# A change to a kernel

A Trainium2 kernel in raw Bass. Each change is traced through the code before it is run; then its result is given, and at the end why.

## The inputs

From the reference program:

~~~python
D_MODEL = 1024
BATCH = 1
SEQ = 512
DEPTH = 1
MIX_WIDTH = D_MODEL
ATTN_WIDTH = MIX_WIDTH // 2
SSM_WIDTH = MIX_WIDTH - ATTN_WIDTH
HEAD_DIM = 64
N_HEADS = ATTN_WIDTH // HEAD_DIM
DILATED_BRANCHES = ((128, 1), (512, 4), (2048, 16))
BLOCK = 128
SSM_GROUP = 16
N_SSM_GROUPS = SSM_WIDTH // SSM_GROUP
STATE_DIM = 64
D_FF = 2816
IN_WIDTH = 3 * ATTN_WIDTH + SSM_WIDTH
NORM_EPS = 1e-6
DT_MIN = 1e-3
DT_MAX = 1e-1
DEPTH_2 = 2
D_MIX = D_MODEL
D_POOL = D_MIX // 2
D_HGRN = D_MIX - D_POOL
POOL_WINDOWS = (2, 4, 8, 16)
N_POOL_GROUPS = len(POOL_WINDOWS)
POOL_GROUP_DIM = D_POOL // N_POOL_GROUPS
HGRN_HEADS = 4
HGRN_HEAD_DIM = D_HGRN // HGRN_HEADS
CHUNK = 64
D_IN = D_POOL + 4 * D_HGRN
D_FF_2 = ((8 * D_MODEL // 3 + 127) // 128) * 128
ALPHA = (2.0 * DEPTH_2) ** 0.25
BETA = (8.0 * DEPTH_2) ** -0.25
LN_EPS = 1e-5
RMS_EPS = 1e-6
_drawn_inputs = setup_inputs
def setup_inputs(seed=0):
    out = dict(first_inputs(seed))
    for name, value in second_inputs(seed + 1).items():
        if name != "x":
            out[name + "_2"] = value
    return out
def setup_inputs(seed=0):
    import zlib
    import numpy as np
    out = dict(_drawn_inputs(seed))
    spreads = {}
    factors = {'a_re': 64.0,
     'b_glu': 8.0,
     'ffn2_post_g': 3.235,
     'pool_scale_2': 8.0,
     'hgrn_norm_g_2': 24.543,
     'b_re': 2.845,
     'b_im': 2.882,
     'c_re': 2.846,
     'c_im': 2.725}
    for name, (base, spread) in spreads.items():
        noise = np.random.default_rng([zlib.crc32(name.encode()), seed]).standard_normal(out[name].shape)
        drawn = base * np.exp(spread * noise) if base else spread * noise
        out[name] = __import__('jax').numpy.asarray(drawn.astype(out[name].dtype))
    for name, factor in factors.items():
        out[name] = (out[name] * factor).astype(out[name].dtype)
    return out
~~~

## The kernel

This version passes the check below. Parts that the changes do not touch are left out, as marked.

~~~python
import math
import concourse.bass as bass
from concourse import mybir
P = 128
T = 512
D = 1024
KD = D // P
NF = 2816 // P
F32 = mybir.dt.float32
F32R = mybir.dt.float32r
U8 = mybir.dt.uint8
ALU = mybir.AluOpType
ACT = mybir.ActivationFunctionType
AX_X = mybir.AxisListType.X
MUL, ADD, SUB = ALU.mult, ALU.add, ALU.subtract
# ... lines 16 to 36 left out
PAIRED = ("a0", "b0", "a1", "b1")
N_PAIRS = (NF // 2 - 1) * 4
HALF = T // 2
KEPT = 4
# ... lines 41 to 45 left out
START = {}
# ... lines 47 to 53 left out
    START[_name] = _at
# ... lines 55 to 57 left out
def stream_plan():
    plan = []
    def groups(name, cols):
        for k in range(KD):
            plan.extend((n, k, c) for n, c in zip(name, cols))
    def halves(name, between=lambda: None):
        plan.extend((name, k, c) for c in range(4) for k in range(4))
        between()
        plan.extend((name, 4 + k, c) for c in range(4) for k in range(4))
# ... lines 67 to 72 stand in the diff
    ffn_in("f1_in", "f1_in", NF)
    rows("f1_out", NF, KD)
    for cols in ((12, 13, 14, 15), (8, 9, 10, 11), (0, 1, 4, 5), (2, 3, 6, 7)):
        groups(("mix_in",) * 4, cols)
    halves("mix_out", lambda: rows("glu", 4, 4))
    ffn_in("f2_in", "f2_in", NF)
# ... lines 79 to 92 stand in the diff
    plan = []
    for l in range(2):
        for n in (1, 2):
            for j in range(2, NF, 2):
                for k in range(4):
                    for kk, jj in ((k, j + 1), (k + 4, j + 1), (k, j), (k + 4, j)):
                        plan.extend((f"{m}{n}_{l}", kk, jj) for m in ("gate", "up"))
    return plan
class Tally:
    def then_inc(self, *a):
        return self
# ... lines 104 to 119 left out
    def done(self, name, *keys, empties=()):
        n = self.count[name] = self.count.get(name, 0) + 1
        if self.counting:
            for key in keys:
                assert key not in self.value, key
                self.value[key] = (name, n)
            for use in empties:
                self.emptied.setdefault(use, []).append((name, n))
        return self.sem(name), 1
    def at(self, key):
        if self.counting:
            return None, 0
        name, n = self.value[key]
        return self.sem(name), n
# ... lines 134 to 139 left out
class Banks:
# ... lines 141 to 143 left out
        self.before = {}
# ... lines 145 to 156 left out
    def let_go(self, use):
        self.held.discard(self.of[use])
def build(nc, x_d, w_d, pair_d, cst_d, s5_d, att_d, msk_d, out_d):
    n_units = w_d.shape[0]
    S = Steps(nc)
    B = Banks()
    top = [1152]
    def at(name, shape, dt, offset=None):
        size = math.prod(shape[1:]) * (1 if dt == U8 else 4)
        if offset is None:
            offset = top[0]
            top[0] += (size + 31) // 32 * 32
        return nc.alloc_sbuf_tensor_at(name, list(shape), dt, offset=offset)
# ... lines 170 to 199 left out
    cb = at("cb", [P, 4, T], F32)
# ... lines 201 to 222 left out
    Al, o_al = ar("Al", [P, NF, T], F32R)
    Af, _ = ar("Af", [P, NF, T], F32, o_al)
    Ah, o_ah = ar("Ah", [P, NF, T], F32R)
    Y, _ = ar("Y", [P, KD, T], F32)
    o_t = o_ah + KEPT * T * 4
    TF, _ = ar("TF", [P, 2, 4, 4, HALF], F32R, o_t)
# ... lines 229 to 231 left out
    praw = [ar(f"praw{i}", [P, 16, P], F32, o)[0] for i, o in enumerate(raw_at)]
# ... lines 233 to 238 left out
    PT, _ = ar("PT", [P, 4, T], F32)
# ... lines 240 to 245 left out
    XS, _ = ar("XS", [P, 64, 2, 16], F32)
# ... lines 247 to 256 left out
    FT, _ = ar("FT", [P, 4, T], F32)
    TT, _ = ar("TT", [P, 4 * T], F32)
# ... lines 259 to 263 left out
    PA, _ = ar("PA", [P, 2, 16 + T], F32)
# ... lines 265 to 268 left out
    def bank(use):
        return bank_t[B.of.get(use, 0)]
# ... lines 271 to 274 left out
    def f32(ap):
        return ap.bitcast(F32)
    landed = [S.sem(f"weights{i}") for i in range(NS)]
    pair_in = [S.sem(f"pairs{i}") for i in range(4)]
# ... lines 279 to 290 left out
    def pair_slots(v):
        li, s = divmod(v, N_PAIRS)
        q = START[PAIRED[li]] // 16 % 2
        return (2, q, 3, 1 - q)[s % 4], (2, q, 1 - q)[s % 3]
    def row_done(st, k):
        return ("x", "f2", k) if st == "a0" else ("X", BEFORE[st], k)
    def pair_landings(v):
        return sum(pair_slots(i)[0] == pair_slots(v)[0] for i in range(v + 1))
    def tensor_program(pe):
        pos = [0]
        def tile(n=1):
            u, t = divmod(pos[0], 8)
            while u in BLANK:
                pos[0] += 8
                u, t = divmod(pos[0], 8)
            if pos[0] == 0:
                pe.wait_ge(*S.at("first lo"))
            if pos[0] == 4 or u and t == 0:
                pe.wait_ge(*S.at(("lo", u)))
            pos[0] += n
            ends = (("unit", u),) if t + n == 8 else ()
            h = u % NS
            return whi[:, h, t * P:(t + n) * P], wlo[:, h, t * P:(t + n) * P], ends
        def open_bank(use, hold=False):
            B.take(use, hold) if S.counting else None
            for sem, n in S.empty(B.before[use]):
                pe.wait_ge(sem, n)
            return bank(use)
# ... lines 319 to 321 left out
        def mm3(b, sh, sl, mh, ml, start, stop, keys):
            pe.matmul(b, sh, mh, start=start, stop=False)
            pe.matmul(b, sl, mh, start=False, stop=False)
            signal(pe.matmul(b, sh, ml, start=False, stop=stop), keys)
        def gemm_group(use, fresh, keys=(), mid=None, idle=0, moving=(Hh, Hl), keep=False):
            mh, ml = moving
            B.take((use, 0), True), B.take((use, 1), True), B.take((use, 2), True), B.take((use, 3), True)
            bs = [bank((use, i)) for i in range(4)]
            tiles = [None] * 4
            keep_on(open_bank((use, 0)), idle)
            for i in range(4):
                hi, lo, ends = tiles[i] = tile()
# ... lines 334 to 341 left out
            for i in range(4):
                hi, lo, ends = tiles[i]
# ... lines 344 to 346 left out
            for k in range(1, KD):
                last = k == KD - 1
                if fresh and k < FIRST:
                    pe.wait_ge(*S.at(("Hh", fresh, k)))
                    for i in range(4):
                        hi, lo, ends = tiles[i] = tile()
# ... lines 353 to 355 left out
                    for i in range(4):
                        hi, lo, ends = tiles[i]
                        signal(pe.matmul(bs[i][:, :], hi, ml[:, k, :], start=False, stop=False), ends)
                else:
# ... lines 360 to 362 left out
                    for i in range(4):
                        hi, lo, ends = tile()
# ... lines 365 to 371 left out
        def gemm_tokens(use, toks, fresh, mid, idle=0, moving=(Hh, Hl)):
            mh, ml = moving
            B.take((use, 0), True), B.take((use, 1), True), B.take((use, 2), True), B.take((use, 3), True)
            bs = [bank((use, i)) for i in range(4)]
            keep_on(open_bank((use, 0)), idle)
            for k in range(KD):
                hi, lo, ends = tile(4)
# ... lines 379 to 394 left out
        def row(use, nk, mh, ml, hk, lk, fresh, keys=(), mid=None):
            b = open_bank(use, True)
            for k in range(nk):
                hi, lo, ends = tile()
# ... lines 399 to 406 left out
        def half_rows(st, hk, lk, mid=None):
            mh, ml = hi_lo.get(st, (Hh, Hl))
            for nb in range(4):
                b = open_bank((st, "row", nb), True)
                for k in range(4):
                    hi, lo, ends = tile()
# ... lines 413 to 418 left out
        def rest_rows(st, hk, lk, mid=None):
            mh, ml = hi_lo.get(st, (Hh, Hl))
            for nb in range(4):
                b = bank((st, "row", nb))
                for k in range(4, 8):
                    hi, lo, ends = tile()
# ... lines 425 to 441 left out
        def col_sums(src, b, first, keys, perm=False):
# ... lines 443 to 463 left out
        def rms_mid(st, perm=False):
# ... lines 465 to 470 left out
        def pair_group(st, j):
            v0 = PAIRED.index(st) * N_PAIRS + (j - 2) * 2
            use = (st, j)
            half = [slice(0, HALF), slice(HALF, T)]
            for k in range(4):
                v = v0 + k
                raw, hi = pair_slots(v)
# ... lines 478 to 499 left out
            for i in range(7):
                B.let_go((use, i))
        def ffn(st, rms, idle):
            if st in PAIRED:
# ... lines 504 to 510 left out
        def bank_squares(st, k):
            if 0 < k < KD - 1 and S.counting:
                B.take((st, "square", k))
        def out_rms(st, rows):
            for nb in rows:
                bank_squares(st, nb)
            post_norm(st)
        def post_norm(st):
# ... lines 519 to 526 stand in the diff
        def out_ln(st, nk, rows):
            for nb in rows(ln_mid(st, nk)):
                late = nk == KD
                if nb == 3 + late:
                    for k in range(4 + late):
# ... lines 532 to 535 left out
            if last:
                for k in range(LAST, KD):
                    B.take((st, "centred", k), True)
            def centred(k, part):
                b = bank((st, "centred", k))
                if part == 0:
                    for sem, n in S.empty(B.before[(st, "centred", k)]):
# ... lines 543 to 583 left out
        def mixer_1():
# ... lines 585 to 678 left out
            def gelu(pair):
                bs = [open_bank(("gelu", 2 * pair + e)) for e in range(2)]
# ... lines 681 to 708 left out
        def mixer_2(st):
# ... lines 710 to 800 left out
            for g in range(4):
                b = open_bank((st, "pool", g))
                hi, lo, ends = tile(5 if g == 3 else 1)
# ... lines 804 to 841 left out
    def scalar_program(act):
        next_hi = [0]
        def hi_to(tile, end=n_units - 1):
            while next_hi[0] <= min(tile // 8 + AHEAD, end):
                hi(next_hi[0])
        def hi(u):
# ... lines 848 to 851 left out
            act.activation(whi[:, u % NS, :], wraw[:, u % NS, :], ACT.Copy).then_inc(*S.done("weights_hi", ("hi", u)))
        def pair_hi(v):
            raw, hi_slot = pair_slots(v)
            s = v % N_PAIRS
            u0 = START[PAIRED[v // N_PAIRS]] // 8
            act.wait_ge(pair_in[raw], 16 * pair_landings(v))
            if s == 0:
                act.wait_ge(*S.at(row_done(PAIRED[v // N_PAIRS], KD - 1)))
            elif s < 3:
                act.wait_ge(*S.at(("unit", u0 + 2 * s - 1)))
            else:
# ... lines 863 to 868 stand in the diff
        def table(func):
            act.activation(epsc[:, 3:4], epsc[:, 0:1], func)
        def split_hi(st, k, src, scale=1.0):
            act.activation(hi_lo.get(st, (Hh, Hl))[0][:, k, :], src, ACT.Copy, scale=scale).then_inc(
                *S.done("moving_hi", ("Hh", st, k)))
# ... lines 874 to 894 left out
        def rms_mid(st, k, n=4):
# ... lines 896 to 899 left out
            if k == KD - 1:
# ... lines 901 to 905 left out
                act.activation(Rb[:, :], bank((st, "rms"))[:, :], ACT.Copy).then_inc(
                    *S.done("scales", ("Rb", st), empties=[(st, "rms")]))
        def scale_x(st):
            for k in range(KD):
                act.wait_ge(*S.at(("Hl", st, k)))
                act.activation(X[:, k, :], X[:, k, :], ACT.Copy, scale=ALPHA).then_inc(
                    *S.done("scales", ("X scaled", st, k)))
        def ffn(st, rms, arena_free, side=None, tmp_free=()):
            for j in range(0, NF, 2):
# ... lines 915 to 925 left out
                for i in range(2):
# ... lines 927 to 930 left out
                    else:
                        if j:
                            act.wait_ge(*S.at(("product", st, j - 2 + i)))
# ... lines 934 to 940 left out
                for i in range(2):
                    act.wait_ge(*S.at(("product", st, j + i)))
                    act.activation(Ah[:, j + i, :], tmp[2 + i][:, :], ACT.Copy).then_inc(
# ... lines 944 to 946 left out
        def ffn_pairs(st, arena_free, tmp_free):
            p = START[st]
            u0 = p // 8
            v0 = PAIRED.index(st) * N_PAIRS
            for k in range(KD):
                hi_to(p + 4 * k + 3, u0 + 3)
            for k in range(4):
                act.wait_ge(*S.at(("T sums", st, k)))
                act.activation(TF[:, 0, :, k, :], Tf[:, :, k, :], ACT.Copy).then_inc(*S.done("moving_hi", ("TF hi", st, k)))
# ... lines 956 to 962 left out
            pair_hi(v0 + 2)
            for key in arena_free:
                act.wait_ge(*S.at(key))
            for i in range(2):
                act.wait_ge(*S.at(("product", st, i)))
                act.activation(Ah[:, i, :], tmp[2 + i], ACT.Copy).then_inc(*S.done("moving_hi", ("Ah", st, i)))
            for j in range(2, NF, 2):
                for k in range(4):
                    s = 2 * (j - 2) + k
                    if 0 < s < N_PAIRS - 2:
                        pair_hi(v0 + s + 2)
                    elif s >= N_PAIRS - 2:
                        hi(u0 + 4 + s - N_PAIRS + 2)
                    if k == 0 and j > 2:
                        silu_pair(st, j - 2)
                    if j == 2:
                        scale_rows(st, 2 * k)
                        scale_rows(st, 2 * k + 1)
# ... lines 981 to 991 stand in the diff
            act.activation(X[:, k, :], X[:, k, :], ACT.Copy, scale=ALPHA).then_inc(
                *S.done("scales", ("X scaled", st, k)))
        def silu_pair(st, j):
            act.wait_ge(*S.at(("blocks", st, j)))
            act.activation(cb[:, :, 0:HALF], cb[:, :, 0:HALF], ACT.Silu).then_inc(*S.done("silu", ("silu", st, j)))
        def split_a(st, j):
            act.wait_ge(*S.at(("product", st, j)))
            act.activation(Ah[:, j, :], Af[:, j, :], ACT.Copy).then_inc(*S.done("moving_hi", ("Ah", st, j)))
        def late_a(st):
# ... lines 1001 to 1008 stand in the diff
            for sem, n in S.empty(B.before.get((st, "square", k))):
                act.wait_ge(sem, n)
            act.activation(bank((st, "square", k))[:, :], src, ACT.Square).then_inc(
                *S.done("squares", ("square", st, k)))
        def out_rms(st, nk, ends, y_free, before):
            for nb in range(KD):
                if st == "f1" and nb == TURN:
                    for q in range(1, 8, 2):
                        hi_to(ends[nb - 1] + 2 * q + 4)
                        turn_w(q)
                hi_to(ends[nb] - 1)
                row = bank((st, "row", nb))[:, :]
                act.wait_ge(*S.at(("full", (st, "row", nb))))
                if nb == KD - 1:
                    table(ACT.Sqrt)
                    act.wait_ge(*S.at(("full", (before, "cols"))))
                    act.activation(sq[:, :], row, ACT.Square).then_inc(*S.done("squares", ("sq", (st, "post"))))
# ... lines 1026 to 1028 left out
                act.activation(Y[:, nb, :], row, ACT.Copy).then_inc(
                    *S.done("rows_out", ("Y", st, nb), empties=[(st, "row", nb)]))
# ... lines 1031 to 1052 left out
        def out_ln(st, nk, ends, then, li, acc_free, used):
            late = nk == KD
            for nb in range(KD):
                if nb == 3 + late:
# ... lines 1057 to 1061 left out
                    act.activation(MUb[:, :], bank((st, "mu"))[:, :], ACT.Copy).then_inc(
# ... lines 1063 to 1085 left out
            for k in range(KD):
# ... lines 1087 to 1095 left out
                if k == 0 and not then:
                    act.wait_ge(*S.at(("full", (st, "second scale"))))
                    act.activation(Rb[:, :], bank((st, "second scale"))[:, :], ACT.Copy).then_inc(
# ... lines 1099 to 1129 left out
        def mixer_1():
# ... lines 1131 to 1252 left out
            ends = [p + 32 + 4 * (nb + 1) if nb < 4 else p + 48 + KD * (nb - 3) for nb in range(KD)]
            out_rms("m1o", KD, ends, [("Hl", "m1o", 7), ("full", ("glu", 3))], "m1")
            post_norm("m1o", "f2", "g_f2pre", "recurrence")
        def mixer_2(l, st, arena_free, before):
# ... lines 1257 to 1261 left out
            for h in range(4):
                b = bank(((st, "f"), h))
                act.activation(FT[:, h, :], b[:, :], ACT.Sigmoid).then_inc(*S.done("silu", ("FT raw", st, h)))
# ... lines 1265 to 1270 left out
            for h in range(4):
                act.activation(QP[:, h, :], bank(((st, "q"), h))[:, :], ACT.Copy, scale=P ** -0.5).then_inc(
# ... lines 1273 to 1276 left out
            for m in range(4):
                act.activation(V2[:, m, :], bank(((st, "v"), m))[:, :], ACT.Copy).then_inc(
# ... lines 1279 to 1283 left out
            for g in range(4):
                act.activation(U3[:, g, 16:16 + T], bank(((st, "u"), g))[:, :], ACT.Copy).then_inc(
                    *S.done("rows_out", ("U3", st, g), empties=[((st, "u"), g)]))
            def far(n):
                for h in range(4):
# ... lines 1289 to 1296 left out
                    ins.then_inc(*S.done("rows_out", ("far", st, n, h), empties=[use]))
            def outputs(h):
                use = (st, "outputs", h)
                act.wait_ge(*S.at(("full", use)))
                act.activation(Oh[:, h, :], bank(use)[:, :], ACT.Copy).then_inc(*S.done("rows_out", ("Oh raw", st, h)))
# ... lines 1302 to 1309 left out
            def pooled_split(g):
# ... lines 1311 to 1313 left out
                act.activation(Ph[:, g, :], tmp[g][:, :], ACT.Copy).then_inc(*S.done("moving_hi", ("Ph", st, g)))
# ... lines 1315 to 1334 left out
                    head_cols(2)
                elif k == 7:
                    head_cols(3)
            p = START[st + " out"]
            so = st + "o"
# ... lines 1340 to 1346 stand in the diff
                    *S.done("silu", ("Sg", st, h), empties=[((st, "g"), h)]))
            for h in range(4):
# ... lines 1349 to 1360 stand in the diff
        act.activation(whi[:, 0, 0:512], wraw[:, 0, 0:512], ACT.Copy).then_inc(*S.done("weights_hi", "first hi"))
        for k in range(KD):
            act.wait_ge(x_in[k], 16)
            pre_norm("f1", "g_f1pre", k, None)
            if k == 0:
                act.wait_ge(*S.at("eps"))
                act.wait_ge(landed[0], 16)
                act.activation(whi[:, 0, 512:1024], wraw[:, 0, 512:1024], ACT.Copy).then_inc(
# ... lines 1369 to 1382 left out
        for l in range(2):
            a, h, b = f"a{l}", f"h{l}", f"b{l}"
            ffn_pairs(a, (("post a", "f2"), ("full", ("f2", "row", 7))) if l == 0 else
                      (("X", "b0", 7), ("full", ("b0", "row", 7))), ("last product", "b0" if l else "f2"))
# ... lines 1387 to 1389 left out
            mixer_2(l, h, ("full", (a, "row", 7)), a)
# ... lines 1391 to 1393 left out
    def vector_program(dve):
        next_lo = [0]
        slot_of = {}
        def lo_to(tile, end=n_units - 1):
            while next_lo[0] <= min(tile // 8 + AHEAD, end):
                lo(next_lo[0])
        def lo(u):
            next_lo[0] = u + 1
            if u in pool_lo or u in BLANK:
                return
# ... lines 1404 to 1415 stand in the diff
        def ffn_pairs(st, arena_free):
            p = START[st]
            u0 = p // 8
# ... lines 1419 to 1430 stand in the diff
                dve.tensor_tensor(tmp[2 + i], bank(((st, 0), 2 + i))[:, :], tmp[i], MUL).then_inc(
                    *S.done("gates", ("product", st, i), empties=[((st, 0), 2 + i)]))
            for key in arena_free:
                dve.wait_ge(*S.at(key))
            for i in range(2):
# ... lines 1436 to 1442 stand in the diff
                    if 0 < s < N_PAIRS - 2:
# ... lines 1444 to 1456 stand in the diff
            c11, c12, c21, c22, u2 = cb[:, 0, :], cb[:, 1, :], cb[:, 2, :], cb[:, 3, :], tmp[4][:, :]
            dve.wait_ge(*S.at(("first product", st, j)))
            dve.wait_ge(*S.at(("full", ((st, j), 3))))
            dve.tensor_tensor(u2, b(3), c11, ADD).then_inc(*S.done("blocks", ("u2", st, j), empties=[((st, j), 3)]))
            dve.wait_ge(*S.at(("u2", st, j)))
            dve.tensor_tensor(c11, b(1), c11, ADD).then_inc(*S.done("blocks", ("c11", st, j), empties=[((st, j), 1)]))
            dve.wait_ge(*S.at(("full", ((st, j), 4))))
            dve.tensor_tensor(c21, b(4), u2, SUB).then_inc(*S.done("blocks", ("w", st, j)))
            dve.wait_ge(*S.at(("w", st, j)))
            dve.tensor_tensor(c21, b(2), c21, ADD).then_inc(*S.done("blocks", ("c21", st, j), empties=[((st, j), 2)]))
            dve.wait_ge(*S.at(("full", ((st, j), 5))))
            dve.tensor_tensor(c12, b(5), u2, ADD).then_inc(*S.done("blocks", ("u4", st, j), empties=[((st, j), 5)]))
            dve.wait_ge(*S.at(("u4", st, j)))
            dve.tensor_tensor(c22, b(4), c12, SUB).then_inc(*S.done("blocks", ("c22", st, j), empties=[((st, j), 4)]))
            dve.wait_ge(*S.at(("full", ((st, j), 6))))
            dve.wait_ge(*S.at(("c22", st, j)))
            dve.tensor_tensor(c12, b(6), c12, ADD).then_inc(*S.done("blocks", ("blocks", st, j), empties=[((st, j), 6)]))
        def product(st, j):
            dve.wait_ge(*S.at(("silu", st, j)))
            last = ((("last product", st, 0), ("last product", st, 1)) if j == NF - 2 else ())
            dve.tensor_tensor(Af[:, j:j + 2, :].rearrange("p j (h t) -> p (j h) t", h=2), cb[:, :, HALF:T], cb[:, :, 0:HALF],
                              MUL).then_inc(*S.done("gates", ("product", st, j), ("product", st, j + 1), *last))
        def split_a(st, j):
            dve.wait_ge(*S.at(("Ah", st, j)))
# ... lines 1481 to 1492 stand in the diff
            if scale is None:
                ins = dve.tensor_tensor(ml[:, k, :], src, f32(mh[:, k, :]), SUB)
            else:
                ins = dve.scalar_tensor_tensor(ml[:, k, :], src, scale, f32(mh[:, k, :]), MUL, SUB)
            ins.then_inc(*S.done("moving_lo", ("Hl", st, k), empties=empties))
# ... lines 1498 to 1508 left out
        def ffn(st, rms, arena_free, side=None):
            for j in range(0, NF, 2):
                p = START[st] + j // 2 * 4 * KD
                for k in range(KD):
                    lo_to(p + 4 * k + 3)
# ... lines 1514 to 1520 left out
                if rms:
                    if j == 0:
                        dve.wait_ge(*S.at(("Rb", st)))
                    for i in range(2):
                        if j:
                            dve.wait_ge(*S.at(("product", st, j - 2 + i)))
                        dve.tensor_tensor(tmp[i][:, :], gate[i], Rb[:, :], MUL).then_inc(
                            *S.done("gates", ("gate in", st, j + i), empties=[((st, j), i)]))
                for i in range(2):
                    dve.wait_ge(*S.at(("gate" if rms else "silu", st, j + i)))
                    if j:
                        dve.wait_ge(*S.at(("Al", st, j - 2 + i)))
# ... lines 1533 to 1538 left out
                for i in range(2):
                    dve.wait_ge(*S.at(("Ah", st, j + i)))
                    dve.tensor_tensor(Al[:, j + i, :], tmp[2 + i][:, :], f32(Ah[:, j + i, :]), SUB).then_inc(
# ... lines 1542 to 1544 left out
        def add_square(st, k, tag):
# ... lines 1546 to 1551 left out
            dve.tensor_tensor(acc[:, :], bank((st, "square", k))[:, :], acc[:, :], ADD).then_inc(
# ... lines 1553 to 1562 left out
        def add_before(st, k):
            if 0 < k < KD - 1:
# ... lines 1565 to 1567 left out
                dve.tensor_tensor(acc[:, :], tmp[k % 4][:, :], acc[:, :], ADD).then_inc(*S.done("sums", *keys))
        def post_norm(st, then, post_g, pre_g):
# ... lines 1570 to 1573 left out
            for j in range(2):
                for sem, n in S.empty(B.before.get((st, "x", j))):
# ... lines 1576 to 1580 left out
            for k in range(KD):
# ... lines 1582 to 1588 left out
                dve.scalar_tensor_tensor(X[:, k, :], bk[:, :], post_g(k), X[:, k, :], MUL, ADD).then_inc(
# ... lines 1590 to 1624 left out
                dve.scalar_tensor_tensor(Y[:, nb, :], bank((st, "row", nb))[:, :], half, X[:, nb, :], MUL, ADD).then_inc(
                    *S.done("rows", ("Y", st, nb), empties=[(st, "row", nb)]))
# ... lines 1627 to 1929 left out
        def mixer_2(l, st):
# ... lines 1931 to 1945 left out
            def decays(li):
# ... lines 1947 to 1964 left out
                dve.tensor_tensor(q4[:, :, 1, :], q4[:, :, 1, :], Tm[:, :, 0:1].to_broadcast([P, nb, m]), MUL).then_inc(
                    *S.done("decays", ("QP", st, li)))
            def level(li):
                if li == 6:
                    decays(7)
                for h in range(4):
# ... lines 1971 to 1976 left out
                    if not li:
                        dve.tensor_tensor(view, src, ident.unsqueeze(1).to_broadcast([P, 4, P]), MUL).then_inc(
# ... lines 1979 to 1995 left out
            def pooled(g):
# ... lines 1997 to 2000 left out
                dve.scalar_tensor_tensor(tmp[g][:, :], src[:, 16:16 + T], 1.0 / w, U3[:, g, 16:16 + T], MUL, SUB).then_inc(
# ... lines 2002 to 2005 left out
                dve.tensor_tensor(tmp[g][:, 0:16], sq[:, 16 * g:16 * g + 16], U3[:, g, 16:32], SUB).then_inc(
                    *S.done("rows", ("pooled", st, g)))
            def pooled_split(g):
                dve.wait_ge(*S.at(("Ph", st, g)))
                dve.tensor_tensor(Pl[:, g, :], tmp[g][:, :], f32(Ph[:, g, :]), SUB).then_inc(
# ... lines 2011 to 2053 left out
                elif k == 7:
                    head_norm(2)
                    head_cols(3)
            p = START[st + " out"]
            so = st + "o"
# ... lines 2059 to 2065 stand in the diff
                dve.wait_ge(*S.at(("Oh", st, h)))
                dve.scalar_tensor_tensor(tmp[h][:, :], Oh[:, h, :], c("hg", l), Sg[:, h, :], MUL, MUL).then_inc(
# ... lines 2068 to 2079 stand in the diff
        dve.wait_ge(*S.at("first hi"))
        dve.tensor_tensor(wlo[:, 0, 0:512], wraw[:, 0, 0:512], f32(whi[:, 0, 0:512]), SUB).then_inc(
            *S.done("weights_lo", "first lo"))
        for k in range(KD):
            split_lo("f1", k, X[:, k, :], c("g_f1pre", k))
            if k == 0:
                dve.wait_ge(*S.at(("hi", 0)))
                dve.tensor_tensor(wlo[:, 0, 512:1024], wraw[:, 0, 512:1024], f32(whi[:, 0, 512:1024]), SUB).then_inc(
# ... lines 2088 to 2103 left out
        for l in range(2):
            a, h, b = f"a{l}", f"h{l}", f"b{l}"
            ffn_pairs(a, (("full", ("f2", "row", 7)),) if l == 0 else (("full", ("b0", "row", 7)),))
# ... lines 2107 to 2112 left out
    def gpsimd_program(pool):
        def lo(u):
            if u in pool_lo:
                pool.wait_ge(*S.at(("hi", u)))
                pool.tensor_tensor(wlo[:, u % NS, :], wraw[:, u % NS, :], f32(whi[:, u % NS, :]), SUB).then_inc(
# ... lines 2118 to 2128 stand in the diff
            pool.wait_ge(*S.at(("third sum", v)))
            pool.tensor_tensor(raw[:, 14:16, :], raw[:, 12:14, :], raw[:, 6:8, :], ADD).then_inc(
                *S.done("pool_pairs", ("sums", v)))
        def token_sums(st):
            a, b = slice(0, HALF), slice(HALF, T)
            for k in range(4):
# ... lines 2135 to 2138 left out
                pool.tensor_tensor(Tf[:, 2, k, :], X[:, k, b], X[:, 4 + k, b], SUB).then_inc(
                    *S.done("pool_pairs", ("T third", st, k)))
                pool.tensor_tensor(Tf[:, 0, k, :], X[:, k, a], X[:, k, b], SUB)
                pool.wait_ge(*S.at(("T third", st, k)))
                pool.tensor_tensor(Tf[:, 1, k, :], Tf[:, 2, k, :], X[:, k, a], SUB).then_inc(
                    *S.done("pool_pairs", ("T second", st, k)))
                pool.wait_ge(*S.at(("T second", st, k)))
                pool.tensor_tensor(Tf[:, 3, k, :], Tf[:, 1, k, :], X[:, 4 + k, a], ADD).then_inc(
                    *S.done("pool_pairs", ("T sums", st, k)))
        def ffn_pairs(st):
            v0 = PAIRED.index(st) * N_PAIRS
            pair_sums(v0)
# ... lines 2151 to 2161 stand in the diff
                pool.tensor_tensor(tmp[j % 2][:, :], tmp[j % 2][:, :], Rb[:, :], MUL).then_inc(
                    *S.done("pool_gates", ("gate", st, j)))
        def out_ln(st, xs, zsum_free):
            pool.wait_ge(*S.at(("Y", st, 1)))
            pool.wait_ge(*S.at(zsum_free))
            pool.tensor_tensor(zsum[:, :], Y[:, 0, :], Y[:, 1, :], ADD).then_inc(*S.done("pool_sums", ("z", st, 1)))
            for nb in range(2, 7):
                if nb == (3 if st != xs + "o" else 4):
                    pool.wait_ge(*S.at(("mu", st)))
                    pool.wait_ge(*S.at(("X scaled", xs, KD - 1)))
                    for k in range(4, KD):
                        pool.tensor_tensor(X[:, k, :], X[:, k, :], MUb[:, :], SUB).then_inc(
                            *S.done("pool_rows", ("X shifted", st, k)))
# ... lines 2175 to 2177 left out
                pool.tensor_tensor(zsum[:, :], zsum[:, :], Y[:, nb, :], ADD).then_inc(*S.done("pool_sums", ("z", st, nb)))
        def powers(i, n):
            return pw[:, i, 0:n, :].rearrange("p m a -> p a m").unsqueeze(3).to_broadcast([P, 16, n, 16])
        def chans(ap, n):
            return ap.unsqueeze(2).to_broadcast([P, 16, n, 16])
# ... lines 2183 to 2187 left out
        def s5_tables():
# ... lines 2189 to 2201 left out
            for i in range(2):
                pool.wait_ge(*S.at(("Al", "f1", NF - 2 + i)))
# ... lines 2204 to 2220 left out
        def mixer_1():
            pool.wait_ge(*S.at(("post a", "f1")))
            pool.wait_ge(*S.at(("full", ("f1", "row", 7))))
            pool.memset(XS[:, 0, :, :], 0.0).then_inc(*S.done("s5_pool", "first state"))
            pool.wait_ge(*S.at(("full", ("turn u", 3))))
            pool.memset(W3[:, :, :], 0.0).then_inc(*S.done("s5_pool", "toeplitz zero"))
            pool.wait_ge(*S.at("first state"))
# ... lines 2228 to 2232 left out
            for j in range(63):
                xj = XS[:, j, :, :].rearrange("p a b -> p (a b)").unsqueeze(1).to_broadcast([P, 2, 32])
                pool.tensor_tensor(st, xj, M, MUL).then_inc(*S.done("s5_pool", ("state product", j)))
                pool.wait_ge(*S.at(("state product", j)))
                pool.tensor_tensor(XS[:, j + 1, :, :], st[:, :, 0:16], FS[:, j, :, :], ADD).then_inc(
# ... lines 2238 to 2240 left out
                pool.tensor_tensor(XS[:, j + 1, :, :], XS[:, j + 1, :, :], st[:, :, 16:32], ADD).then_inc(
# ... lines 2242 to 2247 left out
        def mixer_2(st, a):
            pool.wait_ge(*S.at(("X", a, KD - 1)))
            pool.memset(U3[:, :, 0:16], 0.0)
            pool.memset(PA[:, :, 0:16], 0.0).then_inc(*S.done("pool_rows", ("margins", st)))
# ... lines 2252 to 2309 left out
    def sync_program(sp):
# ... lines 2311 to 2321 left out
        def load_pairs(st):
            u0 = START[st] // 8
            for s in range(N_PAIRS):
                v = PAIRED.index(st) * N_PAIRS + s
                raw = pair_slots(v)[0]
# ... lines 2327 to 2393 left out
    S.counting = False
    S.count = {}
# ... lines 2396 to 2429 left out
def kernel(**inputs):
# ... lines 2431 to 2449 left out
    plan = stream_plan()
# ... lines 2451 to 2453 left out
    for i, at in enumerate(plan):
# ... lines 2455 to 2457 left out
    plan = pair_plan()
# ... lines 2459 to 2503 left out
~~~

## The check

Each version is built for the chip and then run in the instruction-level simulator with its race detector on. The run must end, and the outputs must be finite and agree with the reference within bounds. A version can fail by a data race, a semaphore race, a deadlock, NaN or inf, wrong values, a read of memory that it has not written, or a refusal by the build. The simulator fills memory that was never written with NaN and refuses most reads of bytes that still belong to an earlier tile.

## Change 1, to the kernel above

~~~diff
--- before.py
+++ after.py
@@ -67,6 +67,9 @@
         plan.extend((name, k, c) for c in range(4, KD) for k in range(KD))
     def rows(name, nk, nn):
         plan.extend((name, k, c) for c in range(nn) for k in range(nk))
+    def two_rows(name):
+        plan.extend((name, k, c) for k in range(NF) for c in range(2))
+        plan.extend((name, k, c) for c in range(2, KD) for k in range(NF))
     def ffn_in(gate, up, base):
         for j in range(0, NF, 2):
             groups((gate, gate, up, up), (j, j + 1, base + j, base + j + 1))
@@ -79,14 +82,14 @@
     rows("f2_out", NF, KD)
     for l in range(2):
         groups((f"gate1_{l}",) * 2 + (f"up1_{l}",) * 2, (0, 1, 0, 1))
-        rows(f"down1_{l}", NF, KD)
+        two_rows(f"down1_{l}")
         for c in (8, 4, 12, 0, 16):
             groups((f"in_{l}",) * 4, range(c, c + 4))
         plan.extend((f"pool{g}_{l}", 0, 0) for g in range(4))
         plan.extend([None] * 12)
         halves(f"out_{l}")
         groups((f"gate2_{l}",) * 2 + (f"up2_{l}",) * 2, (0, 1, 0, 1))
-        rows(f"down2_{l}", NF, KD)
+        two_rows(f"down2_{l}")
     assert len(plan) == N_TILES
     return plan
 def pair_plan():
@@ -519,8 +522,23 @@
             rms_cols((st, "post"))
             spread(0, (st, "post rms"), ("spread", (st, "post")), 3)
             B.take((st, "x", 0)), B.take((st, "x", 1))
+        def two_rows(st):
+            bs = [open_bank((st, "row", nb), True) for nb in range(2)]
+            for k in range(NF):
+                pe.wait_ge(*S.at(("Ah", st, k)))
+                pe.wait_ge(*S.at(("Al", st, k)))
+                for nb in range(2):
+                    hi, lo, ends = tile()
+                    mm3(bs[nb][:, :], hi, lo, Ah[:, k, :], Al[:, k, :], k == 0, k == NF - 1,
+                        ends + ((("full", (st, "row", nb)),) if k == NF - 1 else ()))
+            for nb in range(2):
+                B.let_go((st, "row", nb))
         def ffn_out_rows(st, mid=None):
-            for nb in range(KD):
+            if st in PAIRED:
+                two_rows(st)
+                yield 0
+                yield 1
+            for nb in range(2 if st in PAIRED else 0, KD):
                 row((st, "row", nb), NF, Ah, Al, ("Ah", st), ("Al", st), nb == 0, (),
                     (lambda k: mid(k, nb)) if mid is not None else None)
                 yield nb
@@ -863,6 +881,8 @@
                 act.wait_ge(*S.at(("pair unit", v - 3)))
             act.activation(phi[hi_slot][:, 0:6, :], praw[raw][:, 2:8, :], ACT.Copy).then_inc(
                 *S.done("weights_hi", ("pair hi", v)))
+            if s % 4 == 1 and s > 1:
+                first_product(PAIRED[v // N_PAIRS], s // 4 * 2)
             act.wait_ge(*S.at(("sums", v)))
             act.activation(phi[hi_slot][:, 6:14, :], praw[raw][:, 8:16, :], ACT.Copy).then_inc(
                 *S.done("weights_hi", ("sum hi", v)))
@@ -981,11 +1001,12 @@
                     if j == 4 and k == 1:
                         for i in range(2, KEPT):
                             split_a(st, i)
-                    if k == 3:
-                        act.wait_ge(*S.at(("full", ((st, j), 0))))
-                        act.wait_ge(*S.at(("product", st, j - 1)))
-                        act.activation(cb[:, 0, :], bank(((st, j), 0))[:, :], ACT.Copy).then_inc(
-                            *S.done("rows_out", ("first product", st, j), empties=[((st, j), 0)]))
+            first_product(st, NF - 2)
+        def first_product(st, j):
+            act.wait_ge(*S.at(("full", ((st, j), 0))))
+            act.wait_ge(*S.at(("product", st, j - 1)))
+            act.activation(cb[:, 0, :], bank(((st, j), 0))[:, :], ACT.Copy).then_inc(
+                *S.done("rows_out", ("first product", st, j), empties=[((st, j), 0)]))
         def scale_rows(st, k):
             act.wait_ge(*S.at(("Hl", st, k)))
             act.wait_ge(*S.at(("T sums", st, 3)))
@@ -1001,8 +1022,9 @@
             p = START[st + " out"]
             act.wait_ge(*S.at(("full", (st, NF - 2))))
             for j in range(KEPT, NF):
-                hi_to(p + j)
-                if j == NF - 4:
+                if j > 9:
+                    hi_to(p + 2 * j - 16)
+                if j == 9:
                     silu_pair(st, NF - 2)
                 split_a(st, j)
         def square(st, k, src):
@@ -1340,7 +1362,7 @@
             for g in range(4):
                 act.wait_ge(*S.at(("full", (st, "pool", g))))
                 split_hi(so, g, bank((st, "pool", g))[:, :], c("pool_scale", 4 * l + g))
-            hi_to(p + 3)
+            hi_to(p + 15)
             act.wait_ge(*S.at(("full", (st, "g"))))
             for h in range(4):
                 act.activation(Sg[:, h, :], bank(((st, "g"), h))[:, :], ACT.Silu).then_inc(
@@ -1349,12 +1371,12 @@
                 act.wait_ge(*S.at(("gated", st, h)))
                 split_hi(so, 4 + h, tmp[h][:, :])
                 if h == 1:
-                    hi_to(p + 4 + 7)
-            hi_to(p + 4 + 15)
-            ends = [p + 20 + 4 * (nb + 1) if nb < 4 else p + 36 + KD * (nb - 3) for nb in range(KD)]
+                    hi_to(p + 16 + 7)
+            hi_to(p + 16 + 15)
+            ends = [p + 32 + 4 * (nb + 1) if nb < 4 else p + 48 + KD * (nb - 3) for nb in range(KD)]
             out_ln(so, KD, ends, NEXT[st], 3 * l + 1, ("full", (st, "head cols", 2)), None)
         def row_ends(st):
-            return [START[st + " out"] + NF * (nb + 1) for nb in range(KD)]
+            return [START[st + " out"] + NF * (max(nb, 1 if st in PAIRED else 0) + 1) for nb in range(KD)]
         act.wait_ge(cst_in, 16)
         act.activation(identr[:, :], ident, ACT.Copy).then_inc(*S.done("scales", "identr"))
         act.wait_ge(first_in, 16)
@@ -1404,12 +1426,21 @@
             dve.wait_ge(*S.at(("hi", u)))
             dve.tensor_tensor(wlo[:, u % NS, :], wraw[:, u % NS, :], f32(whi[:, u % NS, :]), SUB).then_inc(
                 *S.done("weights_lo", ("lo", u)))
+        def two_sums(v):
+            raw = praw[pair_slots(v)[0]]
+            dve.wait_ge(pair_in[pair_slots(v)[0]], 16 * pair_landings(v))
+            dve.tensor_tensor(raw[:, 8:12, :].rearrange("p (f e) n -> p f (e n)", f=2),
+                              raw[:, 2:6, :].rearrange("p (f e) n -> p f (e n)", f=2),
+                              raw[:, 0:2, :].rearrange("p e n -> p (e n)").unsqueeze(1).to_broadcast([P, 2, 2 * P]),
+                              ADD).then_inc(*S.done("sums_two", ("two sums", v)))
         def pair_lo(v):
             raw, hi_slot = pair_slots(v)
             dve.wait_ge(*S.at(("pair hi", v)))
             dve.wait_ge(*S.at(("sums", v)))
             dve.tensor_tensor(plo[raw][:, 2:8, :], praw[raw][:, 2:8, :], f32(phi[hi_slot][:, 0:6, :]), SUB).then_inc(
                 *S.done("weights_lo", ("pair lo", v)))
+        def sum_lo(v):
+            raw, hi_slot = pair_slots(v)
             dve.wait_ge(*S.at(("sum hi", v)))
             dve.tensor_tensor(plo[raw][:, 8:16, :], praw[raw][:, 8:16, :], f32(phi[hi_slot][:, 6:14, :]), SUB).then_inc(
                 *S.done("weights_lo", ("sum lo", v)))
@@ -1419,12 +1450,16 @@
             v0 = PAIRED.index(st) * N_PAIRS
             for k in range(KD):
                 lo_to(p + 4 * k + 3, u0 + 3)
+            two_sums(v0)
             for k in range(4):
                 dve.wait_ge(*S.at(("TF hi", st, k)))
                 dve.tensor_tensor(TF[:, 1, :, k, :], Tf[:, :, k, :], f32(TF[:, 0, :, k, :]), SUB).then_inc(
                     *S.done("moving_lo", ("TF", st, k)))
             pair_lo(v0)
+            sum_lo(v0)
+            two_sums(v0 + 1)
             pair_lo(v0 + 1)
+            sum_lo(v0 + 1)
             dve.wait_ge(*S.at(("full", (st, 0))))
             for i in range(2):
                 dve.wait_ge(*S.at(("silu", st, i)))
@@ -1436,7 +1471,10 @@
                 dve.wait_ge(*S.at(("Ah", st, i)))
                 dve.tensor_tensor(Al[:, i, :], tmp[2 + i], f32(Ah[:, i, :]), SUB).then_inc(
                     *S.done("moving_lo", ("Al", st, i)))
+            two_sums(v0 + 2)
             pair_lo(v0 + 2)
+            sum_lo(v0 + 2)
+            two_sums(v0 + 3)
             for j in range(2, NF, 2):
                 for k in range(4):
                     s = 2 * (j - 2) + k
@@ -1444,13 +1482,17 @@
                         pair_lo(v0 + s + 2)
                     elif s >= N_PAIRS - 2:
                         lo(u0 + 4 + s - N_PAIRS + 2)
+                    if k == 3:
+                        blocks(st, j)
+                    if 0 < s < N_PAIRS - 2:
+                        sum_lo(v0 + s + 2)
+                    if 0 < s < N_PAIRS - 3:
+                        two_sums(v0 + s + 3)
                     if k == 0 and j > 2:
                         product(st, j - 2)
                     if j == 4 and k == 1:
                         for i in range(2, KEPT):
                             split_a(st, i)
-                    if k == 3:
-                        blocks(st, j)
         def blocks(st, j):
             def b(i):
                 return bank(((st, j), i))[:, :]
@@ -1481,12 +1523,12 @@
             dve.tensor_tensor(Al[:, j, :], Af[:, j, :], f32(Ah[:, j, :]), SUB).then_inc(*S.done("moving_lo", ("Al", st, j)))
         def late_a(st):
             p = START[st + " out"]
-            for j in range(KEPT, NF):
-                lo_to(p + j)
-                if j == NF - 4:
+            for j in range(KEPT + 2, NF):
+                if j > 9:
+                    lo_to(p + 2 * j - 16)
+                if j == 9:
                     product(st, NF - 2)
-                if j % 3:
-                    split_a(st, j)
+                split_a(st, j)
         def split_lo(st, k, src, scale=None, empties=()):
             mh, ml = hi_lo.get(st, (Hh, Hl))
             dve.wait_ge(*S.at(("Hh", st, k)))
@@ -2059,7 +2101,7 @@
             dve.wait_ge(*S.at(("H free", st)))
             for g in range(4):
                 split_lo(so, g, bank((st, "pool", g))[:, :], c("pool_scale", 4 * l + g), [(st, "pool", g)])
-            lo_to(p + 3)
+            lo_to(p + 15)
             head_norm(3)
             for h in range(4):
                 dve.wait_ge(*S.at(("Sg", st, h)))
@@ -2068,12 +2110,12 @@
                     *S.done("gates", ("gated", st, h)))
                 split_lo(so, 4 + h, tmp[h][:, :])
                 if h == 1:
-                    lo_to(p + 4 + 7)
-            lo_to(p + 4 + 15)
-            ends = [p + 20 + 4 * (nb + 1) if nb < 4 else p + 36 + KD * (nb - 3) for nb in range(KD)]
+                    lo_to(p + 16 + 7)
+            lo_to(p + 16 + 15)
+            ends = [p + 32 + 4 * (nb + 1) if nb < 4 else p + 48 + KD * (nb - 3) for nb in range(KD)]
             out_ln(so, KD, ends, NEXT[st], st, 1.0, [], False)
         def row_ends(st):
-            return [START[st + " out"] + NF * (nb + 1) for nb in range(KD)]
+            return [START[st + " out"] + NF * (max(nb, 1 if st in PAIRED else 0) + 1) for nb in range(KD)]
         dve.wait_ge(cst_in, 16)
         dve.tensor_scalar(gh[:, 0:8], c("g_f1post"), 0.5, None, MUL)
         dve.tensor_scalar(gh[:, 8:16], c("g_f2post"), 0.5, None, MUL).then_inc(*S.done("columns", "half gains"))
@@ -2118,11 +2160,6 @@
                     *S.done("weights_lo_pool", ("lo", u)))
         def pair_sums(v):
             raw = praw[pair_slots(v)[0]]
-            pool.wait_ge(pair_in[pair_slots(v)[0]], 16 * pair_landings(v))
-            pool.tensor_tensor(raw[:, 8:12, :].rearrange("p (f e) n -> p f (e n)", f=2),
-                               raw[:, 2:6, :].rearrange("p (f e) n -> p f (e n)", f=2),
-                               raw[:, 0:2, :].rearrange("p e n -> p (e n)").unsqueeze(1).to_broadcast([P, 2, 2 * P]),
-                               ADD).then_inc(*S.done("pool_pairs", ("two sums", v)))
             pool.wait_ge(*S.at(("two sums", v)))
             pool.tensor_tensor(raw[:, 12:14, :], raw[:, 8:10, :], raw[:, 4:6, :], ADD).then_inc(
                 *S.done("pool_pairs", ("third sum", v)))
@@ -2151,11 +2188,10 @@
             token_sums(st)
             for s in range(1, N_PAIRS):
                 pair_sums(v0 + s)
-            for j in range(KEPT, NF):
-                if j % 3 == 0:
-                    pool.wait_ge(*S.at(("Ah", st, j)))
-                    pool.tensor_tensor(Al[:, j, :], Af[:, j, :], f32(Ah[:, j, :]), SUB).then_inc(
-                        *S.done("pool_rows", ("Al", st, j)))
+            for j in range(KEPT, KEPT + 2):
+                pool.wait_ge(*S.at(("Ah", st, j)))
+                pool.tensor_tensor(Al[:, j, :], Af[:, j, :], f32(Ah[:, j, :]), SUB).then_inc(
+                    *S.done("pool_rows", ("Al", st, j)))
         def gates(st):
             for j in range(NF):
                 pool.wait_ge(*S.at(("silu", st, j)))
~~~

### Trace

1. The hunks in order.
 - `stream_plan`: `two_rows` interleaves columns 0 and 1 of `down1`/`down2`; columns 2 to 7 stay in row order.
 - Tensor program: `two_rows(st)` opens two row banks, and `ffn_out_rows` yields 0 and 1 after it.
 - Scalar `pair_hi`: calls `first_product` between its two copies; the old `k == 3` block goes, and one call follows the loop.
 - Scalar `late_a`: new `hi_to` schedule, `silu_pair` at `j == 9`.
 - Scalar `mixer_2` and `row_ends`: new stream offsets.
 - Vector: `two_sums` writes `raw[:, 8:12]` on a new semaphore `sums_two`; `pair_lo` is split into `pair_lo` and `sum_lo`; `blocks` moves; `late_a`, offsets and `row_ends` change.
 - Pool: loses the two-sums block and keeps `Al` rows 4 and 5 only.

2. Does the tile order match? The plan gives `(k, c)` for k = 0..21 and c = 0, 1, which is 44 tiles, then 6 × 22 = 132. The total is 176 = 22 × 8, as before, so `N_TILES` holds. The tensor program calls `tile()` for `nb` 0 then 1 inside each `k`. k = 0 takes tiles 0 and 1; k = 10 takes 20 and 21; k = 21 takes 42 and 43. `row` then starts at tile 44, column 2. The order agrees.

3. Accumulation: `bs[0]` and `bs[1]` are two separate banks, both held by `open_bank(..., True)`, with `start` at k == 0 and `stop` at k == 21. The Trainium skill's PSUM page says that a start flag clears bits over one bank's written quadrants; distinct banks do not disturb each other. `full` is signalled at the last product of each row. Both openings wait on `S.empty(B.before[use])`, whose previous users may be blocks of group 20, emptied by `first_product` and `blocks` before `late_a`. No cycle there.

4. Is any `mid` call lost? Rows 0 and 1 of a paired stage no longer call `mid(k, nb)`. The body of `ln_mid` is left out. The printed consumers of `mu` act at `nb == 3 + late`, so a printed line does not show that rows 0 or 1 carried work. This remains open and no verdict rests on it.

5. Is each first product made once? `N_PAIRS` is (11 − 1) × 4 = 40. `s % 4 == 1 and s > 1` gives s = 5, 9, ..., 37, hence j = 2, 4, ..., 18; the call after the loop gives j = 20. All ten groups are covered. The call `pair_hi(v0 + 5)` sits at loop s = 3, j = 2, k = 3, the place where the old block stood.

6. Can that call deadlock? In `pair_hi(5)` the Scalar engine issues `pair hi` for 5, then waits for `full ((st, 2), 0)`. That needs pairs 0 to 3. Vector did `sum_lo(3)` at s = 1, before waiting at s = 3. At s = 3 Vector runs `pair_lo(5)`, which waits `pair hi` 5 (already issued) and `sums` 5; Pool makes those from `two sums` 5, issued by Vector at s = 2. Then `blocks(2)` waits `first product`, and after it `sum_lo(5)`. Scalar's wait for `sums` 5 is independent of `blocks`. No loop closes.

7. A middle trip, j = 10: `first_product(10)` is in `pair_hi(21)`, at s = 19. It waits `product` 9, made by Vector's `product(8)` at s = 16 after `silu_pair(8)` at Scalar's s = 16. Vector's `blocks(10)` is at s = 19 and sees both. The overwrite of `cb[:, 0, :]` is behind the read of the previous group.

8. Last trip: at s = 38 and 39 both engines do `hi`/`lo` of units u0 + 4 and u0 + 5. Vector enters `blocks(20)` after `lo`; Scalar reaches `first_product(20)` after `hi` of u0 + 5. The old code had the same sequence at this point. It waits `product` 19, done at s = 36.

9. Coverage of `two_sums`: 0, 1, 2, 3 before the loop; `0 < s < 37` gives 4 to 39. `pair_lo` and `sum_lo` cover 0 to 2, then 3 to 39. Each `two_sums(v)` precedes the `pair_lo(v)` that waits on its sums: 4 at s = 1 against s = 2.

10. Can `two_sums` write `raw[:, 8:12]` under a reader? Raw slots repeat every four pairs within a stage. Readers of pair v − 4 include Scalar's `sum hi`, Vector's `sum_lo` and Pool's sums. At s = v − 3 Vector has already issued `pair_lo(v − 1)` and `sum_lo(v − 1)`, whose waits on `sums` and `sum hi` cover earlier pairs. The landing wait `16 * pair_landings(v)` covers the inputs. Pool now waits only `two sums`, which follows that landing, so its reads of `raw[:, 4:8]` are ordered too.

11. Does a landing wait on Vector close a cycle? A reload of v can wait at most on users of v − 4. Their group needs blocks of the group before it, issued by Vector at an earlier s. For v = 8 at s = 5, pair 4 needs `blocks(2)` from s = 3. Closed as far as printed; the waits in `load_pairs`, including those for the arena slots at a stage's first loads, are left out.

12. `Al` coverage: 0, 1 from `tmp`; 2, 3 at j = 4, k = 1; 4, 5 by Pool; 6 to 21 by Vector. `Af` and `Al` share bytes, and each row from 2 on is written in place by one engine after `("Ah", st, j)`. Rows 20 and 21 follow `product(20)` at j == 9; Scalar's `silu_pair(20)` at its j == 9 waits `blocks`, already issued.

13. Weight progress in `late_a`: units u0 + 4 and u0 + 5 exist from the loop, tiles 0 to 15, k = 0 to 7. At j = 10 the call is `hi_to(p + 4)`, at j = 21 `hi_to(p + 26)`, unit 3 + `AHEAD`. A split waiting for an old slot needs matmuls whose rows are behind j: even with `AHEAD` = 3, u0 + 10 needs u0 + 6, k = 8 to 11, at j = 20. Pool's rows 4 and 5 need Scalar's first two splits only. No cycle.

14. Offsets: the plan has 4 pool tiles and 12 blanks, so the halves start at p + 16. The second half rows end at p + 32 + 4(nb + 1), the rest at p + 48 + 8(nb − 3). The new constants equal the plan. For paired rows `ends` is 44, 44, 66, ..., also equal; `hi_to(p + 43)` needs only tiles of the same two rows, whose operands are all issued.

15. Operands: `two_sums` is an SBUF addition of two inputs from the same 128 partitions, legal on Vector. `sums_two` is incremented by Vector alone.

16. No printed line gives a fault. The riskiest new access is Vector's write to `raw[:, 8:12]`, closed by the landing wait together with Vector's earlier waits on `sum hi` and `sums`. The residual doubt is hidden `mid` work in rows 0 and 1 and the arena waits. The forecast is a pass.

Verdict before the run: it passes the check (chance of passing: 73 in 100).

### Result

The version deadlocked.

~~~text
DeadlockException: Deadlock detected!
simulate(): machine quiescent with 56 timeline(s) still parked — deadlock:
  core 0 I-20488: parked on SemWait { wait: SyncWait { sync_type: semaphore, id: 151, ant_name: Some("pool_pairs"), wait_mode: sem_ge_imm, wait_value: Some(18), wait_reg: None }, receive_overhead_ns: 8 }
  core 0 I-24196: parked on SemWait { wait: SyncWait { sync_type: semaphore, id: 129, ant_name: Some("moving_hi"), wait_mode: sem_ge_imm, wait_value: Some(93), wait_reg: None }, receive_overhead_ns: 7 }
  core 0 I-28302: parked on SemWait { wait: SyncWait { sync_type: semaphore, id: 144, ant_name: Some("sums_two"), wait_mode: sem_ge_imm, wait_value: Some(3), wait_reg: None }, receive_overhead_ns: 35 }
[cut]
~~~

## Trying a fix

The message, cut after three of 56 parked waits, shows `sums_two` >= 3, `pool_pairs` >= 18 and `moving_hi` >= 93. The third `two_sums` of stage `a0` is pair 2. Pool's count is 2 for pair 0, 12 for `token_sums`, 2 for pair 1 and 2 for pair 2: 18 is `("sums", 2)`, awaited in Scalar's `pair_hi(v0 + 2)`. Only after that call does Scalar make `("Ah", st, 0)`, likely the 93. Vector waits for that split before the added line `two_sums(v0 + 2)`, for which Pool waits: a cycle of three engines. Pool formerly made this sum without waiting for `Ah`. A repair can issue it before Vector's `Ah` waits; directly before them it keeps the products and arena waits ahead. The sums of pairs 0, 1 and 3 lack this slip.

~~~diff
--- before.py
+++ after.py
@@ -1468,9 +1468,9 @@
             for key in arena_free:
                 dve.wait_ge(*S.at(key))
+            two_sums(v0 + 2)
             for i in range(2):
                 dve.wait_ge(*S.at(("Ah", st, i)))
                 dve.tensor_tensor(Al[:, i, :], tmp[2 + i], f32(Ah[:, i, :]), SUB).then_inc(
                     *S.done("moving_lo", ("Al", st, i)))
-            two_sums(v0 + 2)
             pair_lo(v0 + 2)
             sum_lo(v0 + 2)
~~~

Vector now issues pair 2's first sums before it waits for `Ah`, so Pool, then Scalar's `pair_hi`, then the splits can proceed. The landing wait still guards the write, and the old order already needed that landing before `Ah`. The number of signals is unchanged. What remains is a second fault hidden by the first: the left-out waits of `load_pairs`, slot reuse in the later loop, or the new row order and offsets. A pass is more likely than not. Chance of passing: 77 in 100.

The patched version passed the check.

The run confirms that the cycle is gone and that the build and the simulated run pass; no chip ran the patched version. The patch cures the fault: one call moves ahead of two waits, and nothing of the change is given up. Directly after the two products, ahead of the `arena_free` waits, would also break the cycle. That the awaited `moving_hi` count belongs to the `Ah` split is likely, since its count rests on left-out lines.

## Why change 1 failed

The deciding rule is that an engine does not pass its own unmet wait; it shows in the code and the message. Before the change Pool made the two sums on its own queue, behind the landing wait and Pool's own earlier instructions, and not behind Vector's `Ah` waits. A chip would hang too: the Trainium skill's page on debugging hangs names an unsatisfiable set of semaphore waits as a usual cause. No chip run exists.

The trace in hindsight. Step 9 missed the fault, although each of its statements is true. It wrote "0, 1, 2, 3 before the loop" and checked each `two_sums(v)` only against Vector's own `pair_lo(v)`. It never set call 2 against the `Ah` waits standing directly above it, so a call placed early enough for Vector passed as early enough for Scalar.

Step 6 looked for a cycle at `pair_hi(5)`, and step 11 at reloads inside the loop, with v = 8 as its example. The order of the three engines in the prologue of `ffn_pairs` was not traced against each other, though the printed Scalar prologue and the diff show it.

The tile order, the ten first products, the loop coverage and the offsets recount correctly. Step 16's "No printed line gives a fault" is false, and its pass does not follow, because those checks left the prologue out. Its residual doubts, hidden `mid` work and the arena waits, were not where the fault lay; the patched version passed with both untouched. Step 1's "keeps" is also wrong, though it does not bear on the fault: Pool made `Al` rows 6, 9, ..., 21 before, and rows 4 and 5 are new to it.

To carry over. When a change moves a producer to another engine's queue, list every wait ahead of its new place, the prologue before the loop included, and check that none depends, directly or through other engines, on what the moved producer supplies.
